# A change to a kernel

A Trainium2 kernel in raw Bass. Each change is traced through the code before it is run; then its result is given, and at the end why.

## The inputs

From the reference program:

~~~python
D_MODEL = 1024
BATCH = 1
SEQ = 256
DEPTH = 2
N_HEADS = 16
QK_NOPE_DIM = 64
QK_ROPE_DIM = 32
QK_DIM = QK_NOPE_DIM + QK_ROPE_DIM
V_HEAD_DIM = 64
Q_LORA_RANK = 384
KV_LORA_RANK = 256
ROPE_THETA = 10000.0
Q_BLOCK = 128
HYENA_WIDTH = 1024
HYENA_ORDER = 2
SHORT_CONV_WIDTH = 3
FILTER_EMB_DIM = 33
FILTER_HIDDEN = 64
DECAY_TARGET = 1e-2
FAST_DECAY_PCT = 0.3
SLOW_DECAY_PCT = 1.5
N_EXPERTS = 16
EC_CAPACITY_FACTOR = 2
EXPERT_FF = 1408
N_BRANCHES = 2
RMS_EPS = 1e-6
COL_Q = 0
COL_KV = COL_Q + Q_LORA_RANK
COL_KROPE = COL_KV + KV_LORA_RANK
COL_HYENA = COL_KROPE + QK_ROPE_DIM
COL_GATE = COL_HYENA + (HYENA_ORDER + 1) * HYENA_WIDTH
IN_COLS = COL_GATE + N_BRANCHES * D_MODEL
kernel_name = "hybrid_mla_hyena_ec_moe_encoder"
~~~

The reference program's inputs, by name, type and shape:

~~~text
x: float32 [1, 256, 1024]
norm1_w: float32 [2, 1024]
w_in: float32 [2, 1024, 5792]
q_a_norm_w: float32 [2, 384]
w_q_b: float32 [2, 384, 1536]
kv_a_norm_w: float32 [2, 256]
w_kv_b: float32 [2, 256, 2048]
q_norm_w: float32 [2, 96]
k_norm_w: float32 [2, 96]
short_conv_w: float32 [2, 3, 3072]
short_conv_b: float32 [2, 3072]
filt_w1: float32 [2, 33, 64]
filt_b1: float32 [2, 64]
filt_freq1: float32 [2, 64]
filt_w2: float32 [2, 64, 64]
filt_b2: float32 [2, 64]
filt_freq2: float32 [2, 64]
filt_w3: float32 [2, 64, 2048]
filt_skip: float32 [2, 2, 1024]
w_attn_branch: float32 [2, 1024, 1024]
w_hyena_branch: float32 [2, 1024, 1024]
w_out: float32 [2, 1024, 1024]
norm2_w: float32 [2, 1024]
router_w: float32 [2, 1024, 16]
expert_w_gate: float32 [2, 16, 1024, 1408]
expert_w_up: float32 [2, 16, 1024, 1408]
expert_w_down: float32 [2, 16, 1408, 1024]
~~~

## The kernel

This version passes the check below. Parts that the changes do not touch are left out, as marked.

~~~python
from contextlib import ExitStack
import concourse.bass as bass
from concourse import mybir
F32 = mybir.dt.float32
ALU = mybir.AluOpType
ACT = mybir.ActivationFunctionType
AX = mybir.AxisListType
ds = bass.ds
P = 128
D, S, DEPTH = 1024, 256, 2
SB, DB = S // P, D // P
NH, NOPE, ROPE, VD = 16, 64, 32, 64
QK = NOPE + ROPE
HALF = ROPE // 2
QR, KVR = 384, 256
LAT = QR + ROPE + KVR
QB, KVB = QR // P, KVR // P
E, FF = 16, 1408
CAP = 2 * S // E
GROUP = P // CAP
NG = E // GROUP
CT = P // CAP
FB = 3
FT = FB * P
NF_TILES = FF // P
TILES = [[FB * j + b for j in range(CT) if FB * j + b < NF_TILES] for b in range(FB)]
QW = [min(FT, FF - FT * j) for j in range(CT)]
# ... lines 28 to 34 stand in the diff
UNIT = DB * 512
NU, RING, RING_UNITS = 17, 5, 14
SLOT_AT = (0, 4096, 9856, 13952, 18176)
SLOT = DB * FF
M1AT = 8192
M2AT = M1AT + DB * LAT
IA = DB + 1
UP_TAIL = 5
A_COLS = IA * FF
GBU = 2 * SLOT - A_COLS
SPARE = 3584
REGION = 12 * 1024 + SPARE + DB * S + 3072
SCR = NF_TILES * D + A_COLS - REGION
# ... lines 48 to 52 left out
C_ID = 0
# ... lines 54 to 57 left out
C_EPS = C_ONES + 1
C_SUM = C_EPS + 1
C_F = C_SUM + E
# ... lines 61 to 63 left out
C_N = C_TRI + P
# ... lines 65 to 71 left out
V_CW = V_KVA + KVB
# ... lines 73 to 76 left out
W_N2, W_RT = 0, DB
EP = 32
W_N = DB + DB * EP
def build(nc, x, vecs, fvecs, qkw_in, consts_in, decay_in, w_lat, w_q_b, units_in,
          filt12, filt3, w_ga, w_gbu, w_down, w_down_last, out):
    with ExitStack() as ctx:
# ... lines 83 to 92 left out
        xnT_t = sb("xnT", DB * S)
        uT_t = region[:, REGION:REGION + 24 * S]
        late = sb("late", FT + 80)
        cst = sb("consts", C_N)
        vec = sb("vec", V_N)
        fvec = sb("fvec", W_N)
        qkw = sb("qkw", 2 * QK)
        small = sb("small", 344)
        ps_t = ctx.enter_context(nc.psum_tensor("ps", [P, 8, 512], F32))
        def bank(b, n=512, off=0, rows=P, row0=0):
            return ps_t[row0:row0 + rows, b, off:off + n]
        ident = cst[:, C_ID:C_ID + P]
        x3 = xt[:, :].rearrange("p (b d) -> p b d", b=SB)
        xnT = xnT_t[:, :].rearrange("p (i s) -> p i s", i=DB)
        xn2 = xnT_t[:, :].rearrange("p (b d) -> p b d", b=SB)
        uT = uT_t[:, :].rearrange("p (c s) -> p c s", s=S)
        aT = aT_t[:, :].rearrange("p (i s) -> p i s", s=S)
# ... lines 110 to 112 left out
        k0 = SB * NH * QK
        k4 = R[:, k0:2 * k0].rearrange("p (b h c) -> p b h c", b=SB, h=NH)
        v_t = R[:, 2 * k0:2 * k0 + SB * D].rearrange("p (b c) -> p b c", b=SB)
# ... lines 116 to 138 left out
        mT = uT_t[:, 2048:4096].rearrange("p (i s) -> p i s", s=S)
        xs = uT_t[:, SCR:SCR + 1024].rearrange("p (i c) -> p i c", i=DB)
        o_sb = uT_t[:, SCR + 1024:SCR + 2048]
        gsel = uT_t[:, SCR + 2048:SCR + 2304].rearrange("p (b c) -> p b c", b=SB)
        gselT = uT_t[:, SCR + 2304:SCR + 2560]
        sil = uT_t[:, SCR + 2560:SCR + 2560 + FT]
# ... lines 145 to 151 stand in the diff
        aff = late[:, FT + 16:FT + 16 + SB * E].rearrange("p (b e) -> p b e", b=SB)
        pos = late[:, FT + 48:FT + 48 + SB * E].rearrange("p (b e) -> p b e", b=SB)
        ones = cst[:, C_ONES:C_ONES + 1]
        n1 = small[:, 0:4]
# ... lines 156 to 164 left out
        n2 = small[:, 278:282]
        lmax = small[:, 282:286]
        kt = small[:, 286:288]
        n2b = small[:, 336:338]
# ... lines 169 to 183 left out
        def unit8(n):
            return unit(n).rearrange("p (i c) -> p i c", i=DB)
        wkv = unit(0).rearrange("p (i c) -> p i c", i=KVB)
        wg_a = (ring[:, GBU:2 * SLOT], region[:, NF_TILES * D:NF_TILES * D + A_COLS])
        wg = [[a[:, i * FF:(i + 1) * FF] for i in range(DB)] for a in wg_a]
        wgbu = ring[:, 0:GBU]
# ... lines 190 to 196 stand in the diff
        qkT_psum qkT_act score_psum max_dve exp_act p_dve pT_psum pT_dve pv_psum oT_act
# ... lines 198 to 204 stand in the diff
        s = {n: sem(n) for n in names}
        x_in = [sem(f"x_in{t}") for t in range(SB)]
        wlat_in = [sem(f"wlat_in{k}") for k in range(2)]
        wd_in = [sem(f"wd_in{b}") for b in range(3)]
        wga_in = [sem(f"wga_in{i}") for i in range(2)]
# ... lines 210 to 213 left out
        def _(sp):
            for L in range(DEPTH):
                def unit_is_used(n):
                    if n == 0:
                        sp.wait_ge(s["kv_psum"], (L + 1) * 8)
                    elif n < 7:
                        sp.wait_ge(s["proj_psum"], L * 24 + 4 * n)
                    elif n < 11:
                        sp.wait_ge(s["gate_psum"], L * 8 + (4 if n < 9 else 8))
# ... lines 223 to 229 stand in the diff
                else:
                    sp.wait_ge(s["post_dve"], L * 4 + FREE)
                    sp.dma_start(vec[:, :], vecs[L]).then_inc(s["vec_in"], 16)
                sp.wait_ge(s["up_done"], L * E + FREE)
                for k in range(2):
                    cols = slice(DB * LAT // 2 * k, DB * LAT // 2 * (k + 1))
                    sp.dma_start(ring[:, M1AT + cols.start:M1AT + cols.stop], w_lat[L, :, cols]).then_inc(wlat_in[k], 16)
                sp.dma_start(unit(1), units_in[L, 1]).then_inc(unit_in[unit_slot(1)], 16)
                sp.dma_start(m2, w_q_b[L].rearrange("(i p) c -> p i c", p=P)).then_inc(s["wqb_in"], 16)
                sp.dma_start(unit(0), units_in[L, 0]).then_inc(unit_in[unit_slot(0)], 16)
                sp.dma_start(qkw[:, :], qkw_in[ds(L, 1), :].to_broadcast([P, 2 * QK])).then_inc(s["qkw_in"], 16)
                if L == 0:
                    sp.dma_start(cst[:, C_F:C_N], consts_in[:, C_F:C_N]).then_inc(s["dft_in"], 16)
                sp.wait_ge(s["xs_dve"], L * NG * 2 + FREE)
                sp.dma_start(fvec[:, :], fvecs[L]).then_inc(s["fvec_in"], 16)
                def load_gate_a(e):
                    sp.dma_start(wg_a[e % 2], w_ga[L * E + e]).then_inc(wga_in[e % 2], 16)
                def load_gate_b_up(e):
                    sp.dma_start(wgbu, w_gbu[L * E + e]).then_inc(s["wgbu_in"], 16)
                def load_gate_a_first(cols):
                    sp.dma_start(wg_a[0][:, cols], w_ga[L * E, :, cols]).then_inc(wga_in[0], 16)
                def load_gate_a_second(c0, c1):
                    cols = slice(c0 - NF_TILES * D, c1 - NF_TILES * D)
# ... lines 253 to 258 stand in the diff
                def load_down(e):
                    sp.dma_start(R[:, 0:NF_TILES * D], w_down[L * E + e]).then_inc(wd_in[0], 16)
                def load_down_block(e, b, arrived):
                    cols = slice(CT * D * b, CT * D * b + len(TILES[b]) * D)
                    sp.dma_start(R[:, cols], w_down[L * E + e, :, cols]).then_inc(arrived, 16)
# ... lines 264 to 269 left out
                for k, (reader, count) in enumerate((("prod_dve", 2), ("prod_dve", 4), ("prod_dve", 4))):
                    sp.wait_ge(s[reader], L * 4 + count)
# ... lines 272 to 274 left out
                load_gate_a_first(slice(UNIT, A_COLS))
                unit_is_used(11)
                unit_is_used(12)
                sp.wait_ge(s["merged_dve"], L * 8 + 3)
                load_gate_b_up(0)
                sp.wait_ge(s["merged_dve"], L * 8 + 6)
                load_gate_a_second(12 * 1024, 12 * 1024 + SPARE)
                unit_is_used(13)
                load_gate_a_first(slice(0, UNIT))
                for b in range(FB):
                    unit_is_used(RING_UNITS + b)
                    load_down_block(0, b, wd_in[0])
                    if b == 0:
                        sp.wait_ge(s["merged_dve"], (L + 1) * 8)
# ... lines 289 to 295 stand in the diff
                        sp.wait_ge(s["gate_h"], L * E + 1)
                        load_gate_a_third(slice(0, 4 * FF), s["wga_third_in"])
                        sp.wait_ge(s["gate_a"], L * E + 1)
                        load_gate_a_third(slice(4 * FF, A_COLS), wga_in[0])
                    elif e < E - 2:
# ... lines 301 to 310 stand in the diff
                    else:
                        for b, (c0, c1) in enumerate(((0, NF_TILES), (NF_TILES, 2 * NF_TILES - 3), (2 * NF_TILES - 3, 2 * NF_TILES))):
                            cols = slice(c0 * HW, c1 * HW)
                            sp.dma_start(R[:, cols], w_down_last[L, :, cols]).then_inc(wd_in[b], 16)
            for k, (rows, cols) in enumerate(((slice(0, S), slice(0, HW)), (slice(0, P), slice(HW, D)), (slice(P, S), slice(HW, D)))):
                sp.wait_ge(s["x_dve"], DEPTH * E * 4 + X_FREE - 2 + k)
                sp.dma_start(out[0, rows, cols].rearrange("(b p) d -> p b d", p=P),
                             x3[:, rows.start // P:rows.stop // P, cols]).then_inc(s["out_done"], 16)
            sp.wait_ge(s["out_done"], 48)
        @block.gpsimd
        def _(pool):
            for L in range(DEPTH):
# ... lines 323 to 334 left out
                pool.drain()
# ... lines 336 to 343 left out
                for it in range(4):
                    pool.wait_ge(s["habs_act"], L * 4 + it + 1)
                    nc.gpsimd.tensor_tensor(habs[:, 0:HW], habs[:, 0:HW], habs[:, HW:2 * HW],
                                            ALU.add).then_inc(s["habs_pool"], 1)
        @block.tensor
        def _(pe):
            mm = nc.tensor.matmul
            tp = nc.tensor.transpose
            def unit_arrived(L, n):
                if n >= RING_UNITS:
                    pe.wait_ge(late_in[n - RING_UNITS], 16 * (L + 1))
                else:
                    pe.wait_ge(unit_in[unit_slot(n)], 16 * (L * UNITS_IN_SLOT[unit_slot(n)] + n // RING + 1))
            for n in ("gate_done", "up_done", "o_psum"):
                pe.sem_inc(s[n], FREE)
            for L in range(DEPTH):
                pe.wait_ge(s["consts_in"], 16)
# ... lines 361 to 420 left out
                pe.wait_ge(s["dft_in"], 16)
                pe.wait_ge(s["filt_in"], 48 * (L + 1))
                mm(bank(7, S), w12[0:33, 0:P], cst[0:33, C_FEAT:C_FEAT + S],
                   start=True, stop=True).then_inc(s["filt_psum"], 1)
                pe.wait_ge(s["wqb_in"], 16 * (L + 1))
                pe.wait_ge(s["latT_dve"], 2 * (L + 1))
                pe.wait_ge(s["latT_act"], L + 1)
                for g in range(6):
# ... lines 429 to 435 left out
                    if g == 1:
                        pe.wait_ge(s["consts_in"], 16)
                        pe.wait_ge(s["sin_act"], 2 * L + 1)
                        mm(bank(7, S), w12[:, 64:64 + P], h1T, start=True, stop=True).then_inc(s["filt_psum"], 1)
# ... lines 440 to 578 left out
                def branch(i, g):
# ... lines 580 to 587 left out
                    elif g == 0:
                        pe.wait_ge(s["merged_dve"], L * 8 + i - 1)
# ... lines 590 to 632 left out
                from_spectrum(3)
                branch(1, 0)
                branch(0, 1)
                branch(1, 1)
# ... lines 637 to 685 stand in the diff
                m.then_inc(s["leftT_psum"], 1)
                pe.wait_ge(s["dft_in"], 16)
                pe.wait_ge(s["picked_dve"], L + 1)
                tri = cst[:, C_TRI:C_TRI + P]
                mm(bank(6, SB * E, S), tri, picked, start=True, stop=False)
                mm(bank(6, E, S + E), ones.to_broadcast([P, P]), picked[:, 0:E], start=False,
# ... lines 692 to 698 stand in the diff
                        for t in range(SB):
                            m = mm(bank(i // 4, P, (i % 4) * P), xn2[:, t, i * P:(i + 1) * P], pick[:, t],
                                   start=t == 0, stop=t == SB - 1)
                        if i % 4 == 3:
                            m.then_inc(s["xs_psum"], 1)
                    for q in range(GROUP):
                        e = g * GROUP + q
                        n = L * E + e
                        def product(b, w, i):
                            for j in range(CT):
                                m = mm(bank(b, QW[j], rows=CAP, row0=CAP * j), xs[:, i, q * CAP:(q + 1) * CAP],
                                       w[i][:, j * FT:j * FT + QW[j]], start=i == 0, stop=i == DB - 1)
                            return m
                        if q % 2 == 0:
                            pe.wait_ge(wga_in[0], L * (8 * E + 16) + 32 * g + 16 * (q // 2) + 32)
                        else:
# ... lines 715 to 720 stand in the diff
                                pe.wait_ge(s["xs_dve"], 2 * (L * NG + g) + i // 4 + 1 + FREE)
                            m = product(2, wg[q % 2], i)
                            if i == 3:
                                m.then_inc(s["gate_h"], 1)
                        m.then_inc(s["gate_done"], 1)
                        pe.wait_ge(s["hid_dve"], n + FREE)
                        product(3, wu[q % 2], 0).then_inc(s["gate_a"], 1)
                        pe.wait_ge(s["wgbu_in"], 16 * (L * E + 1 + e))
                        for i in range(1, DB):
                            if last and q == GROUP - 1 and i == UP_TAIL:
                                pe.wait_ge(s["wu_tail_in"], 16 * (L + 1))
# ... lines 732 to 734 left out
                        for t in range(SB):
                            m = tp(bank(4, P, t * P), gsel[:, t], ident)
                        m.then_inc(s["gselT_psum"], 1)
                        pe.wait_ge(s["hid_dve"], n + 1 + FREE)
                        for b in range(FB):
                            r = CAP * len(TILES[b])
                            m = tp(bank(5, r, b * P), hid_e[0:r, b * P:(b + 1) * P], ident[0:r, 0:r])
# ... lines 742 to 746 left out
                        if last and q == GROUP - 1:
                            last_output(n)
                            return
                        for b in range(FB):
                            for c in range(2):
                                for j in range(len(TILES[b])):
                                    m = mm(bank(c, rows=CAP, row0=CAP * j),
# ... lines 754 to 765 left out
                def to_tokens(n, k, t, c):
                    pe.wait_ge(s["x_dve"], n * 4 + max(k - 1, 0) + X_FREE)
                    mm(bank(6 + k % 2), gselT[:, t * P:(t + 1) * P], o_sb[:, c * 512:(c + 1) * 512],
                       start=True, stop=True).then_inc(s["y2_psum"], 1)
                def last_output(n):
                    def tiles(c, r0, r1):
                        for r in range(r0, r1):
                            b, j = r // CT, r % CT
                            m = mm(bank(c, rows=CAP, row0=CAP * j), hT[:, b * P + CAP * j:b * P + CAP * (j + 1)],
# ... lines 775 to 782 left out
                    for t in range(SB):
                        to_tokens(n, t, t, 0)
                    pe.wait_ge(wd_in[2], 16 * (L + 1))
                    tiles(1, NF_TILES - 3, NF_TILES).then_inc(s["o_psum"], 1)
# ... lines 787 to 795 stand in the diff
            def conv(L, b):
                ch = uT_block(b)
                act.wait_ge(s["proj_psum"], L * 24 + b + 1)
                af(uT[:, ch], bank(b % 2, S), ACT.Identity, bias=vec[:, V_CB + ch:V_CB + ch + 1],
                   scale=vec[:, V_CW + 24 + ch:V_CW + 25 + ch]).then_inc(s["conv_act"], 1)
            def load_sqrt_table():
                af(small[:, 339:340], small[:, 338:339], ACT.Sqrt)
            eps = cst[:, C_EPS:C_EPS + 1]
            act.dma_start(cst[:, 0:C_F], consts_in[:, 0:C_F]).then_inc(s["consts_in"], 16)
            act.dma_start(vec[:, :], vecs[0]).then_inc(s["vec_in"], 16)
            act.wait_ge(s["one_dve"], 1)
            for n in ("sil_act", "o_act"):
                act.sem_inc(s[n], FREE)
            for L in range(DEPTH):
                load_sqrt_table()
                def squares_of_x(t):
# ... lines 812 to 815 left out
                    af(W[:, t * D:(t + 1) * D], x3[:, t], ACT.Square, accum_out=n1[:, t:t + 1])
                squares_of_x(0)
                act.wait_ge(s["vec_in"], 16 * (L + 1))
                for b in (0, 1, 3):
                    act.wait_ge(s["xT_psum"], L * 2 + 1 + b // 2)
                    for i in (2 * b, 2 * b + 1):
                        m = af(xw[:, i], bank(b, S, (i % 2) * S), ACT.Copy, scale=vec[:, V_N1 + i:V_N1 + i + 1])
                    m.then_inc(s["xw_act"], 1)
                squares_of_x(1)
                act.wait_ge(s["consts_in"], 16)
                act.drain()
                af(n1[:, 2:4], n1[:, 0:2], ACT.Sqrt, bias=eps, scale=1.0 / D).then_inc(s["norm1_rms"], 1)
                act.dma_start(w12, filt12[L]).then_inc(s["filt_in"], 16)
                for t in range(SB):
                    act.dma_start(w3[64 * t:64 * (t + 1)], filt3[L]).then_inc(s["filt_in"], 16)
                act.wait_ge(s["lat_psum"], L + 1)
                for t in range(SB):
                    af(uT_t[:, t * KSC:t * KSC + QR], bank(4 + 2 * t, QR), ACT.Square, accum_out=lr[:, t:t + 1])
                    af(uT_t[:, t * KSC + QR:t * KSC + QR + KVR], bank(5 + 2 * t, KVR), ACT.Square,
                       accum_out=lr[:, 2 + t:3 + t])
                act.wait_ge(s["r2_dve"], L + 1)
                act.drain()
# ... lines 838 to 843 left out
                af(latT[:, 3], bank(3, S, S), ACT.Copy, scale=vec[:, V_KVA:V_KVA + 1]).then_inc(s["latT_act"], 1)
                conv(L, 1)
                act.wait_ge(s["arg_dve"], 2 * L + 1)
                af(h1T, rr[:, 2 * S:3 * S], ACT.Sin).then_inc(s["sin_act"], 1)
                qsq_flat = uT_t[:, 3072:6144]
                for g in range(6):
# ... lines 850 to 852 left out
                    af(q_t[:, t, c * 512:(c + 1) * 512], bank((3 + g) % 7), ACT.Copy).then_inc(s["q_act"], 1)
# ... lines 854 to 858 left out
                for t in range(SB):
                    act.wait_ge(s["kv_dve"], L * 8 + 4 * t + 2)
                    af(ksq[:, t], k4[:, t, :, 0:NOPE], ACT.Square).then_inc(s["ksq_act"], 1)
                act.dma_start(decay, decay_in).then_inc(s["decay_in"], 16)
                act.wait_ge(s["qkss_dve"], L + 1)
                af(rqk[:, :], ssqk[:, :], ACT.Sqrt, bias=eps, scale=1.0 / QK).then_inc(s["qkrms_act"], 1)
# ... lines 865 to 867 left out
                for h in range(NH + 1):
                    if h < NH:
                        act.wait_ge(s["qkT_psum"], L * NH + h + 1)
                        af(qkT[0:QK, h % 2], bank(2, rows=QK), ACT.Copy).then_inc(s["qkT_act"], 1)
                        act.wait_ge(s["max_dve"], L * NH + h + 1)
                        for t in range(SB):
                            c = 2 * (h % 2) + t
                            m = af(p_t[:, h % 2, t], bank(3 + h % 2, S, t * S), ACT.Exp, bias=nmax[:, c:c + 1],
                                   accum_out=rsum[:, c:c + 1])
                        m.then_inc(s["exp_act"], 1)
                        conv(L, next(blocks))
                    if h >= 1 and h % 2 == 0:
                        g = h - 1
                        act.wait_ge(s["pv_psum"], L * (NH // 2) + g // 2 + 1)
                        af(aT[:, g // 2], bank(7, S), ACT.Copy).then_inc(s["oT_act"], 1)
                def sigmoids(i, dst, b):
                    act.wait_ge(s["gate_psum"], L * 8 + i + 1)
                    af(dst, bank(b), ACT.Sigmoid).then_inc(s["sig_act"], 1)
                sigmoids(0, sg[0], 2)
                def abs_h(it):
# ... lines 888 to 890 left out
                    af(habs, W[:, 1024 * (it % 2):1024 * (it % 2 + 1)], ACT.Abs).then_inc(s["habs_act"], 1)
                def z_out(it):
                    act.wait_ge(s["zT_psum"], L * 4 + it + 1)
                    for par in range(2):
                        m = af(z_t[:, it % 2, par], bank(par), ACT.Copy)
                    m.then_inc(s["z_act"], 1)
                def odd_filter(it):
                    n, c = it // 2, it % 2
                    for f in range(2):
                        act.wait_ge(s["dft_psum"], L * 8 + 2 * it + f + 1)
                        af(spec[0:NK, n, 2 + f, c * HW:(c + 1) * HW], bank(4 + 2 * f, rows=NK),
                           ACT.Copy).then_inc(s["hodd_act"], 1)
                def odd_z(it):
                    if it >= 1:
                        act.wait_ge(s["prod_dve"], L * 4 + it)
                    for f in range(2):
                        act.wait_ge(s["zf_psum"], L * 8 + 2 * it + f + 1)
                        af(ab[:, 2 + f], bank(2 * f + 1, rows=NK), ACT.Copy).then_inc(s["odd_act"], 1)
# ... lines 909 to 925 left out
                sigmoids(4, sg[4], 7)
                z_out(3)
                sigmoids(5, sg[5], 7)
# ... lines 929 to 963 stand in the diff
                    act.wait_ge(s["hid_dve"], n + FREE)
                    af(sil[:, 0:2 * P], bank(2, 2 * P), ACT.Silu)
                    af(sil[0:ROWS_LAST, 2 * P:FT], bank(2, P, 2 * P, rows=ROWS_LAST),
                       ACT.Silu).then_inc(s["sil_act"], 1)
                    act.wait_ge(s["gselT_psum"], n + 1)
                    af(gselT, bank(4, S), ACT.Copy).then_inc(s["gselT_act"], 1)
                    if last:
# ... lines 971 to 973 left out
                    af(o_sb[:, 0:512], bank(0), ACT.Copy).then_inc(s["o_act"], 1)
                with act.Fori(0, E - 1) as e:
# ... lines 976 to 978 left out
        def _(dve):
            tt, ts, stt = nc.vector.tensor_tensor, nc.vector.tensor_scalar, nc.vector.scalar_tensor_tensor
            recip, copy, reduce = nc.vector.reciprocal, nc.vector.tensor_copy, nc.vector.tensor_reduce
            def conv(L, b):
# ... lines 983 to 987 left out
                dve.drain()
                stt(uT[:, ch, 0:S - 1], bank(pb, S - 1, 1), vec[:, V_CW + 48 + ch:V_CW + 49 + ch],
                    uT[:, ch, 0:S - 1], ALU.mult, ALU.add).then_inc(s["conv_dve"], 1)
            def sine_argument(L, k):
# ... lines 992 to 994 left out
                ts(a, bank(7, S, rows=64), vec[0:64, c:c + 1], vec[0:64, c + 1:c + 2], ALU.add, ALU.mult)
                dve.drain()
                ts(turns, a, 1.0 / TWO_PI, ROUND, ALU.mult, ALU.add)
                dve.drain()
                ts(turns, turns, ROUND, None, ALU.subtract)
                dve.drain()
                src = a
                for part in TWO_PI_PARTS:
                    stt(rest, turns, -part, src, ALU.mult, ALU.add)
                    dve.drain()
                    src = rest
                ts(rest, rest, PI_BELOW, -PI_BELOW, ALU.min, ALU.max).then_inc(s["arg_dve"], 1)
            def rope(T, A, B, cos, sin, swap=None):
# ... lines 1008 to 1010 left out
                dve.drain()
                tt(T[:, :, 0], A[:, :, 0], B[:, :, 0], ALU.subtract)
                tt(T[:, :, 1], A[:, :, 1], B[:, :, 1], ALU.add)
            nc.vector.memset(small[:, 338:339], 1.0).then_inc(s["one_dve"], 1)
# ... lines 1015 to 1017 left out
            for L in range(DEPTH):
                dve.wait_ge(s["vec_in"], 16 * (L + 1))
# ... lines 1020 to 1024 left out
                recip(n1[:, 0:2], n1[:, 2:4]).then_inc(s["r_dve"], 1)
                dve.drain()
# ... lines 1027 to 1035 left out
                dve.drain()
                lr_kt = lr[:, 0:4].rearrange("p (k t) -> p k t", t=SB)
                tt(lr_kt, lr_kt, n1[:, 0:2].unsqueeze(1).to_broadcast([P, 2, SB]), ALU.mult)
                dve.drain()
# ... lines 1040 to 1049 left out
                ts(latT[:, 4], bank(4, S), vec[:, V_KVA + 1:V_KVA + 2], None, ALU.mult).then_inc(s["latT_dve"], 1)
# ... lines 1051 to 1053 left out
                dve.wait_ge(s["qkw_in"], 16 * (L + 1))
                ts(qkw[:, 0:QK], qkw[:, 0:QK], QK ** -0.5, None, ALU.mult).then_inc(s["qkw_scaled"], 1)
                dve.wait_ge(s["consts_in"], 16)
# ... lines 1057 to 1061 left out
                dve.drain()
                reduce(kss, krA2, AX.X, ALU.add)
                dve.drain()
# ... lines 1065 to 1085 left out
                dve.drain()
# ... lines 1087 to 1091 left out
                recip(rqk[:, :], rqk[:, :]).then_inc(s["rqk_dve"], 1)
                dve.drain()
                for t in range(SB):
# ... lines 1095 to 1110 left out
                    dve.drain()
# ... lines 1112 to 1115 left out
                for h in range(NH + 1):
                    g = h - 1
                    if h >= 1:
# ... lines 1119 to 1121 left out
                        dve.drain()
# ... lines 1123 to 1127 left out
                    if h < NH:
                        dve.wait_ge(s["score_psum"], L * NH + h + 1)
                        reduce(nmax[:, 2 * (h % 2):2 * (h % 2) + 2],
                               bank(3 + h % 2).rearrange("p (t k) -> p t k", t=SB), AX.X, ALU.max,
                               negate=True).then_inc(s["max_dve"], 1)
                    if h >= 1:
                        dve.wait_ge(s["pT_psum"], L * NH + g + 1)
                        copy(W[:, 1024 + 512 * (g % 2):1536 + 512 * (g % 2)], bank(5 + g % 2)).then_inc(s["pT_dve"], 1)
                    if h < NH - 1:
                        conv(L, next(blocks))
                def decayed(it):
                    if it == 0:
                        dve.wait_ge(s["decay_in"], 16 * (L + 1))
# ... lines 1141 to 1149 left out
                for it in range(4):
# ... lines 1151 to 1154 left out
                    for f in range(2):
# ... lines 1156 to 1158 left out
                        tt(odd, even, odd, ALU.subtract).then_inc(s["spec_dve"], 1)
                    dve.wait_ge(s["hsum_psum"], L * 4 + it + 1)
                    k = n * DB + 4 * c
                    copy(hsum[:, k:k + 4], bank(2, 4)).then_inc(s["spec_dve"], 1)
                    dve.drain()
                    recip(hinv[:, k:k + 4], hsum[:, k:k + 4])
                    tt(hskip[:, k:k + 4], hsum[:, k:k + 4], vec[:, V_SKIP + k:V_SKIP + k + 4], ALU.mult)
                    dve.drain()
                def sums(it):
                    dve.drain()
                    for f in range(2):
# ... lines 1170 to 1172 left out
                        tt(odd, even, odd, ALU.subtract).then_inc(s["b_dve"], 1)
                def products(it):
# ... lines 1175 to 1178 left out
                    dve.drain()
                    tt(terms[:, :], ab[:, :], filt, ALU.mult)
                    dve.drain()
                    for f in range(2):
                        tt(ab_f[f], ab_f[f], filt_f[1 - f], ALU.mult)
                    dve.drain()
                    tt(terms_f[0], terms_f[0], terms_f[1], ALU.subtract)
                    dve.drain()
                    tt(terms_f[1], ab_f[0], ab_f[1], ALU.add).then_inc(s["prod_dve"], 1)
                def spectrum(it):
                    dve.drain()
                    if it >= 1:
                        dve.wait_ge(s["y_psum"], L * 8 + 2 * it)
                    for par, op in enumerate((ALU.add, ALU.subtract)):
                        m = tt(yf[:, 2 * par:2 * par + 2], terms[:, 0:2], terms[:, 2:4], op)
                    m.then_inc(s["yf_dve"], 1)
                def gate_z(it):
                    n, c = it // 2, it % 2
                    for jj in range(2):
# ... lines 1198 to 1204 left out
                        dve.drain()
# ... lines 1206 to 1226 left out
                for i in range(DB):
                    dve.wait_ge(s["sig_act"], L * 8 + i + 1)
                    dve.wait_ge(s["branch_psum"], L * 8 + i + 1)
                    gm = gm_t[:, i % 2]
# ... lines 1231 to 1262 stand in the diff
                    nc.vector.max(top8, left)
                    dve.drain()
                    m = nc.vector.match_replace(work, top8, left, -1.0)
                    dve.drain()
# ... lines 1267 to 1269 left out
                ts(picked, bank(7, SB * E), 0.0, None, ALU.is_lt).then_inc(s["picked_dve"], 1)
                dve.wait_ge(s["rank_psum"], L + 1)
                dve.drain()
                tt(pos_flat, picked, bank(6, SB * E, S), ALU.mult)
                dve.drain()
                def group(g, last):
                    for t in range(SB):
                        m = tt(pick[:, t].rearrange("p (q c) -> p q c", q=GROUP),
                               cst[:, C_IOTA:C_IOTA + P].rearrange("p (q c) -> p q c", q=GROUP),
                               pos[:, t, ds(g * GROUP, GROUP)].unsqueeze(2).to_broadcast([P, GROUP, CAP]),
                               ALU.is_equal)
                    m.then_inc(s["pick_dve"], 1)
                    for b in range(2):
                        dve.wait_ge(s["xs_psum"], 2 * (L * NG + g) + b + 1)
                        tt(xs[:, 4 * b:4 * b + 4], bank(b).rearrange("p (i c) -> p i c", i=4),
                               fvec[:, W_N2 + 4 * b:W_N2 + 4 * b + 4].unsqueeze(2).to_broadcast([P, 4, P]),
                               ALU.mult).then_inc(s["xs_dve"], 1)
                    for q in range(GROUP):
                        e = g * GROUP + q
                        n = L * E + e
                        for t in range(SB):
                            m = ts(gsel[:, t], cst[:, C_IOTA:C_IOTA + P], pos[:, t, ds(e, 1)],
                                   aff[:, t, ds(e, 1)], ALU.is_equal, ALU.mult)
                        m.then_inc(s["gsel_dve"], 1)
                        dve.wait_ge(s["sil_act"], n + 1 + FREE)
                        dve.wait_ge(s["up_done"], n + 1 + FREE)
                        tt(hid_e[:, 0:2 * P], sil[:, 0:2 * P], bank(3, 2 * P), ALU.mult)
                        tt(hid_e[0:ROWS_LAST, 2 * P:FT], sil[0:ROWS_LAST, 2 * P:FT],
                           bank(3, P, 2 * P, rows=ROWS_LAST), ALU.mult).then_inc(s["hid_dve"], 1)
                        dve.wait_ge(s["hT_psum"], n + 1)
                        copy(hT[:, 0:2 * P + ROWS_LAST], bank(5, 2 * P + ROWS_LAST)).then_inc(s["hT_dve"], 1)
                        for k in range(4):
                            t, c = k // 2, k % 2
                            if last and q == GROUP - 1:
                                t, c = c, t
                            if k == (2 if last and q == GROUP - 1 else 0):
                                dve.wait_ge(s["o_psum"], n + 1 + FREE)
                                copy(o_sb[:, 512:1024], bank(1)).then_inc(s["o_dve"], 1)
                            dve.wait_ge(s["y2_psum"], n * 4 + k + 1)
                            xc = x3[:, t, c * 512:(c + 1) * 512]
                            tt(xc, xc, bank(6 + k % 2), ALU.add).then_inc(s["x_dve"], 1)
# ... lines 1311 to 1350 left out
def kernel(**inputs):
# ... lines 1352 to 1355 left out
    def cols(v):
# ... lines 1357 to 1411 left out
~~~

## The check

Each version is built for the chip and then run in the instruction-level simulator with its race detector on. The run must end, and the outputs must be finite and agree with the reference within bounds. A version can fail by a data race, a semaphore race, a deadlock, NaN or inf, wrong values, a read of memory that it has not written, or a refusal by the build. The simulator fills memory that was never written with NaN and refuses most reads of bytes that still belong to an earlier tile.

## Change 1, to the kernel above

~~~diff
--- before.py
+++ after.py
@@ -28,7 +28,7 @@
 ROWS_LAST = CAP * len(TILES[FB - 1])
 NF = 384
 HW = 512
-WARM = 4
+WARM = 5
 EPS = 1e-6
 FREE = 1
 X_FREE = 3
@@ -145,7 +145,7 @@
         hid_e = sil
         pick = uT_t[:, SCR + 2560 + FT:SCR + 2816 + FT].rearrange("p (b c) -> p b c", b=SB)
         hT = late[:, 0:FT]
-        lgT = o_sb[:, 0:S]
+        lgT = o_sb[:, 3 * S:4 * S]
         work = o_sb[0:E, S:2 * S]
         picked = o_sb[:, 2 * S:2 * S + SB * E]
         top8 = late[0:E, FT:FT + 8]
@@ -190,7 +190,7 @@
         wu = [[a[:, DB * FF:A_COLS]] + [ring[:, i * FF:(i + 1) * FF] for i in range(DB - 1)] for a in wg_a]
         wd = R[:, 0:NF_TILES * D].rearrange("p (r d) -> p r d", r=NF_TILES)
         wd_last = R[:, 0:NF_TILES * D].rearrange("p (c r d) -> p c r d", c=2, r=NF_TILES)
-        names = """one_dve consts_in dft_in vec_in fvec_in qkw_in filt_in decay_in wqb_in wgbu_in wga_third_in wu_tail_in out_done
+        names = """one_dve consts_in dft_in vec_in fvec_in qkw_in filt_in decay_in wqb_in wgbu_in wga_third_in wga_last_in wu_tail_in out_done
         norm1_rms r_dve r2_dve xT_psum xw_dve xw_act r_psum xnT_dve lat_psum lat_rms lat_ready latT_psum latT_dve latT_act
         filt_psum arg_dve sin_act q_psum q_act kv_psum kv_dve ksq_act qkss_dve qkrms_act qw_pool kw_pool rqk_dve qkr_pool qkw_scaled qk_ready
         proj_psum conv_act conv_dve
@@ -198,7 +198,7 @@
         f3_psum h_dve habs_act habs_pool dft_psum hsum_psum hodd_act spec_dve
         zT_psum z_act zf_psum odd_act b_dve prod_dve yf_dve y_psum post_dve
         gate_psum branch_psum sig_act merged_dve
-        wout_psum xmid_dve norm2_rms xn2_act xn2T_psum xn2T_dve xn2T_act lgT_psum lgT_dve lg_psum lmax_dve lexp_act
+        wout_psum xmid_dve n2_dve norm2_rms xn2_act xn2T_psum xn2T_dve xn2T_act lgT_psum lgT_dve lg_psum lmax_dve lexp_act
         aff_dve affT_psum left_dve leftT_psum picked_dve rank_psum
         pick_dve xs_psum xs_dve gsel_dve gselT_psum gselT_act gate_h gate_a gate_done up_done sil_act hid_dve hT_psum hT_dve
         o_half_psum o_psum o_act o_dve y2_psum x_dve""".split()
@@ -223,7 +223,7 @@
                     elif n < 15:
                         sp.wait_ge(s["branch_psum"], L * 8 + (4 if n < 13 else 8))
                     else:
-                        sp.wait_ge(s["wout_psum"], L * 4 + 2 * (n - 14))
+                        sp.wait_ge(s["wout_psum"], L * 4 + (3 if n == 15 else 4))
                 if L == 0:
                     for t in range(SB):
                         sp.dma_start(x3[:, t], x[0, t * P:(t + 1) * P]).then_inc(x_in[t], 16)
@@ -253,6 +253,8 @@
                     sp.dma_start(region[:, c0:c1], w_ga[L * E + 1, :, cols]).then_inc(wga_in[1], 16)
                 def load_gate_a_third(cols, arrived):
                     sp.dma_start(wg_a[0][:, cols], w_ga[L * E + 2, :, cols]).then_inc(arrived, 16)
+                def load_gate_a_last(cols, arrived):
+                    sp.dma_start(wg_a[1][:, cols], w_ga[L * E + E - 1, :, cols]).then_inc(arrived, 16)
                 def load_gate_b_up_last(e):
                     for cols, arrived in ((slice(0, (UP_TAIL - 1) * FF), "wgbu_in"), (slice((UP_TAIL - 1) * FF, GBU), "wu_tail_in")):
                         sp.dma_start(wgbu[:, cols], w_gbu[L * E + e, :, cols]).then_inc(s[arrived], 16)
@@ -289,7 +291,7 @@
                         load_gate_a_second(REGION - 3072, REGION + 2048)
                 load_gate_a_second(NF_TILES * D, 12 * 1024)
                 load_gate_a_second(REGION + 2048, REGION + SCR)
-                sp.wait_ge(s["lgT_psum"], L + 1)
+                sp.wait_ge(s["lgT_psum"], (L + 1) * SB)
                 load_gate_a_second(12 * 1024 + SPARE, REGION - 3072)
                 for e in range(1, E):
                     if e == 1:
@@ -301,10 +303,12 @@
                         sp.wait_ge(s["gate_a"], L * E + e)
                         load_gate_a(e + 1)
                     elif e == E - 1:
-                        sp.wait_ge(s["gate_a"], L * E + e - 1)
-                        load_gate_a(e)
+                        load_gate_a_last(slice(2 * FF, A_COLS), wga_in[1])
                     sp.wait_ge(s["up_done"], L * E + e + FREE)
                     (load_gate_b_up if e < E - 1 else load_gate_b_up_last)(e)
+                    if e == E - 2:
+                        sp.wait_ge(s["gate_a"], L * E + e)
+                        load_gate_a_last(slice(0, 2 * FF), s["wga_last_in"])
                     sp.wait_ge(s["o_psum"], L * E + e + FREE)
                     if e < E - 1:
                         load_down(e)
@@ -637,49 +641,62 @@
                 for i in range(2, DB):
                     branch(i, 0)
                     branch(i, 1)
-                def x_transposed(c):
-                    for t in range(SB):
-                        pe.wait_ge(s["xmid_dve"], L * 4 + 2 * c + t + 1)
-                        for b in (2 * c, 2 * c + 1):
-                            for i in (2 * b, 2 * b + 1):
-                                m = tp(bank(b, P, i % 2 * S + t * P), x3[:, t, i * P:(i + 1) * P], ident)
-                            if t == 1:
-                                m.then_inc(s["xn2T_psum"], 1)
+                def w_out(t, c, k0, k1):
+                    if t == 0 and k0 == 0:
+                        unit_arrived(L, 15 + c)
+                    for k in range(k0, k1):
+                        if t == 0 and c == 0 and k == DB - 1:
+                            pe.wait_ge(s["merged_dve"], (L + 1) * 8)
+                        m = mm(bank(4 + 2 * t + c), mT[:, k, t * P:(t + 1) * P], unit8(15 + c)[:, k],
+                               start=k == 0, stop=k == DB - 1)
+                    if k1 == DB:
+                        m.then_inc(s["wout_psum"], 1)
+                def x_transposed(t, c):
+                    pe.wait_ge(s["xmid_dve"], L * 4 + 2 * t + c + 1)
+                    for b in (2 * c, 2 * c + 1):
+                        for i in (2 * b, 2 * b + 1):
+                            m = tp(bank(b, P, i % 2 * S + t * P), x3[:, t, i * P:(i + 1) * P], ident)
+                        m.then_inc(s["xn2T_psum"], 1)
+                def logits_by_k(t):
+                    for i in range(DB):
+                        if i % 4 == 0:
+                            pe.wait_ge(s["xn2T_dve"], 4 * L + 2 * t + 1 + i // 4)
+                            pe.wait_ge(s["xn2T_act"], 4 * L + 2 * t + 1 + i // 4)
+                        m = mm(bank(4, P, t * P, rows=EP, row0=EP * (i % 4)),
+                               fvec[:, W_RT + i * EP:W_RT + (i + 1) * EP], aT[:, i, t * P:(t + 1) * P],
+                               start=i < 4, stop=i >= 4)
+                    m.then_inc(s["lgT_psum"], 1)
+                def logits(t):
+                    pe.wait_ge(s["lgT_dve"], 2 * L + t + 1)
+                    mm(bank(5 + t, E, t * E), lgT[:, t * P:(t + 1) * P], cst[:, C_SUM:C_SUM + E],
+                       start=True, stop=True).then_inc(s["lg_psum"], 1)
                 pe.wait_ge(s["merged_dve"], L * 8 + 7)
-                for c in range(2):
-                    n = 15 + c
-                    unit_arrived(L, n)
-                    for t in range(SB):
-                        if c and t:
-                            x_transposed(0)
-                        for k in range(DB):
-                            if c == 0 and t == 0 and k == DB - 1:
-                                pe.wait_ge(s["merged_dve"], (L + 1) * 8)
-                            m = mm(bank(4 + 2 * c + t), mT[:, k, t * P:(t + 1) * P], unit8(n)[:, k],
-                                   start=k == 0, stop=k == DB - 1)
-                        m.then_inc(s["wout_psum"], 1)
-                x_transposed(1)
+                pe.wait_ge(s["consts_in"], 16)
+                w_out(0, 0, 0, DB)
+                w_out(0, 1, 0, DB)
+                w_out(1, 0, 0, DB)
+                x_transposed(0, 0)
+                x_transposed(0, 1)
+                w_out(1, 1, 0, 3)
                 pe.wait_ge(s["fvec_in"], 16 * (L + 1))
-                for i in range(DB):
-                    if i % 4 == 0:
-                        pe.wait_ge(s["xn2T_dve"], 2 * L + 1 + i // 4)
-                        pe.wait_ge(s["xn2T_act"], 2 * L + 1 + i // 4)
-                    m = mm(bank(4, S, rows=EP, row0=EP * (i % 4)), fvec[:, W_RT + i * EP:W_RT + (i + 1) * EP], aT[:, i],
-                           start=i < 4, stop=i >= 4)
-                m.then_inc(s["lgT_psum"], 1)
-                pe.wait_ge(s["consts_in"], 16)
-                pe.wait_ge(s["lgT_dve"], L + 1)
-                for t in range(SB):
-                    m = mm(bank(5, E, t * E), lgT[:, t * P:(t + 1) * P], cst[:, C_SUM:C_SUM + E], start=True, stop=True)
-                m.then_inc(s["lg_psum"], 1)
-                pe.wait_ge(s["aff_dve"], L + 1)
+                logits_by_k(0)
+                x_transposed(1, 0)
+                w_out(1, 1, 3, 6)
+                logits(0)
+                w_out(1, 1, 6, DB)
+                x_transposed(1, 1)
+                logits_by_k(1)
+                logits(1)
+                def warm(count):
+                    for _ in range(count):
+                        mm(bank(0, S), ident, x3[:, 0, 0:S], start=True, stop=True)
+                warm(2)
+                pe.wait_ge(s["aff_dve"], (L + 1) * SB)
                 for t in range(SB):
                     m = tp(bank(6, P, t * P, rows=E), aff[:, t], ident)
                 m.then_inc(s["affT_psum"], 1)
                 pe.wait_ge(s["consts_in"], 16)
-                pe.wait_ge(s["xn2_act"], L + 1)
-                for _ in range(WARM):
-                    mm(bank(0, S), ident, xn2[:, 0, 0:S], start=True, stop=True)
+                warm(WARM)
                 pe.wait_ge(s["left_dve"], L + 1)
                 for t in range(SB):
                     m = tp(bank(7, E, t * E), work[:, t * P:(t + 1) * P], ident[0:E, 0:E])
@@ -692,7 +709,7 @@
                    stop=True).then_inc(s["rank_psum"], 1)
                 def group(g, last):
                     pe.wait_ge(s["pick_dve"], L * NG + g + 1)
-                    pe.wait_ge(s["xn2_act"], L + 1)
+                    pe.wait_ge(s["xn2_act"], (L + 1) * SB)
                     pe.wait_ge(s["o_act"], L * E + g * GROUP + FREE)
                     pe.wait_ge(s["o_dve"], L * E + g * GROUP + FREE)
                     for i in range(DB):
@@ -715,6 +732,8 @@
                             pe.wait_ge(wga_in[1], L * (8 * E + 64) + 32 * g + 16 * (q // 2) + 80)
                         if q == 2:
                             pe.wait_ge(s["wga_third_in"], 16 * (L + 1))
+                        if last and q == GROUP - 1:
+                            pe.wait_ge(s["wga_last_in"], 16 * (L + 1))
                         pe.wait_ge(s["sil_act"], n + FREE)
                         for i in range(DB):
                             if q == 0 and i % 4 == 0:
@@ -787,9 +806,8 @@
                     pe.wait_ge(s["o_dve"], n + 1 + FREE)
                     for t in range(SB):
                         to_tokens(n, SB + t, t, 1)
-                with pe.Fori(0, NG - 1) as g:
-                    group(g, False)
-                group(NG - 1, True)
+                for g in range(NG):
+                    group(g, g == NG - 1)
         @block.scalar
         def _(act):
             af = nc.scalar.activation
@@ -929,35 +947,46 @@
                 odd_z(3)
                 for i in range(6, DB):
                     sigmoids(i, sg[i], 7)
-                def squares(c):
-                    act.wait_ge(s["xmid_dve"], L * 4 + 2 * c + 2)
-                    for t in range(SB):
-                        af(xnT_t[:, t * HW:(t + 1) * HW], x3[:, t, c * HW:(c + 1) * HW], ACT.Square,
-                           accum_out=(n2, n2b)[c][:, t:t + 1])
+                def squares(t, c):
+                    act.wait_ge(s["xmid_dve"], L * 4 + 2 * t + c + 1)
+                    af(xnT_t[:, D + c * HW:D + (c + 1) * HW], x3[:, t, c * HW:(c + 1) * HW], ACT.Square,
+                       accum_out=(n2, n2b)[c][:, t:t + 1])
                     act.drain()
-                def scaled_copies(b):
-                    act.wait_ge(s["xn2T_psum"], L * 4 + b + 1)
+                def mean_of_first(t):
+                    af(n2[:, 2 + t:3 + t], n2[:, t:t + 1], ACT.Identity, bias=eps, scale=1.0 / D)
+                    act.drain()
+                def root(t):
+                    af(n2[:, 2 + t:3 + t], n2b[:, t:t + 1], ACT.Sqrt, bias=n2[:, 2 + t:3 + t],
+                       scale=1.0 / D).then_inc(s["norm2_rms"], 1)
+                def scaled_copies(t, b):
+                    act.wait_ge(s["xn2T_psum"], L * 8 + 4 * t + b + 1)
                     for i in (2 * b, 2 * b + 1):
-                        m = af(aT[:, i], bank(b, S, (i % 2) * S), ACT.Copy, scale=fvec[:, W_N2 + i:W_N2 + i + 1])
+                        m = af(aT[:, i, t * P:(t + 1) * P], bank(b, P, (i % 2) * S + t * P), ACT.Copy,
+                               scale=fvec[:, W_N2 + i:W_N2 + i + 1])
                     m.then_inc(s["xn2T_act"], 1)
+                def normed(t):
+                    act.wait_ge(s["n2_dve"], L * SB + t + 1)
+                    af(xn2[:, t], x3[:, t], ACT.Copy, scale=n2[:, t:t + 1]).then_inc(s["xn2_act"], 1)
                 load_sqrt_table()
-                squares(0)
+                squares(0, 0)
                 act.wait_ge(s["fvec_in"], 16 * (L + 1))
-                af(n2[:, 2:4], n2[:, 0:2], ACT.Identity, bias=eps, scale=1.0 / D)
-                scaled_copies(1)
-                scaled_copies(3)
-                squares(1)
+                mean_of_first(0)
+                squares(0, 1)
+                root(0)
+                scaled_copies(0, 1)
+                scaled_copies(0, 3)
+                normed(0)
+                squares(1, 0)
+                mean_of_first(1)
+                scaled_copies(1, 1)
+                squares(1, 1)
+                root(1)
+                scaled_copies(1, 3)
                 for t in range(SB):
-                    m = af(n2[:, 2 + t:3 + t], n2b[:, t:t + 1], ACT.Sqrt, bias=n2[:, 2 + t:3 + t], scale=1.0 / D)
-                m.then_inc(s["norm2_rms"], 1)
-                act.wait_ge(s["lmax_dve"], L + 1)
-                for t in range(SB):
-                    m = af(aff[:, t], bank(5, E, t * E), ACT.Exp, bias=lmax[:, t:t + 1],
-                           scale=n2[:, t:t + 1], accum_out=lmax[:, 2 + t:3 + t])
-                m.then_inc(s["lexp_act"], 1)
-                for t in range(SB):
-                    m = af(xn2[:, t], x3[:, t], ACT.Copy, scale=n2[:, t:t + 1])
-                m.then_inc(s["xn2_act"], 1)
+                    act.wait_ge(s["lmax_dve"], L * SB + t + 1)
+                    af(aff[:, t], bank(5 + t, E, t * E), ACT.Exp, bias=lmax[:, t:t + 1],
+                       scale=n2[:, t:t + 1], accum_out=lmax[:, 2 + t:3 + t]).then_inc(s["lexp_act"], 1)
+                normed(1)
                 def expert(e, last):
                     n = L * E + e
                     act.wait_ge(s["gate_done"], n + 1 + FREE)
@@ -1231,32 +1260,50 @@
                     tt(gm, sg[i], bank(2 * (i % 2) + 1), ALU.mult)
                     dve.drain()
                     tt(mT[:, i], gm[:, 0:S], gm[:, S:2 * S], ALU.add).then_inc(s["merged_dve"], 1)
-                for k in range(4):
-                    c, t = k // 2, k % 2
+                def x_mid(k):
+                    t, c = k // 2, k % 2
                     dve.wait_ge(s["wout_psum"], L * 4 + k + 1)
                     xc = x3[:, t, c * 512:(c + 1) * 512]
                     tt(xc, xc, bank(4 + k), ALU.add).then_inc(s["xmid_dve"], 1)
+                def scaled_copies(t, b):
+                    dve.wait_ge(s["xn2T_psum"], L * 8 + 4 * t + b + 1)
+                    for i in (2 * b, 2 * b + 1):
+                        m = ts(aT[:, i, t * P:(t + 1) * P], bank(b, P, (i % 2) * S + t * P),
+                               fvec[:, W_N2 + i:W_N2 + i + 1], None, ALU.mult)
+                    m.then_inc(s["xn2T_dve"], 1)
+                def logits_by_k(t):
+                    dve.wait_ge(s["lgT_psum"], L * SB + t + 1)
+                    copy(lgT[:, t * P:(t + 1) * P], bank(4, P, t * P)).then_inc(s["lgT_dve"], 1)
+                def inverse_norm(t):
+                    dve.wait_ge(s["norm2_rms"], L * SB + t + 1)
+                    recip(n2[:, t:t + 1], n2[:, 2 + t:3 + t]).then_inc(s["n2_dve"], 1)
+                def largest(t):
+                    dve.wait_ge(s["lg_psum"], L * SB + t + 1)
+                    reduce(lmax[:, t:t + 1], bank(5 + t, E, t * E), AX.X, ALU.max, negate=True)
+                    dve.drain()
+                    tt(lmax[:, t:t + 1], lmax[:, t:t + 1], n2[:, t:t + 1], ALU.mult).then_inc(s["lmax_dve"], 1)
+                def affinities(t):
+                    dve.wait_ge(s["lexp_act"], L * SB + t + 1)
+                    recip(lmax[:, 2 + t:3 + t], lmax[:, 2 + t:3 + t])
+                    dve.drain()
+                    ts(aff[:, t], aff[:, t], lmax[:, 2 + t:3 + t], None, ALU.mult).then_inc(s["aff_dve"], 1)
                 dve.wait_ge(s["fvec_in"], 16 * (L + 1))
-                for b in (0, 2):
-                    dve.wait_ge(s["xn2T_psum"], L * 4 + b + 1)
-                    for i in (2 * b, 2 * b + 1):
-                        m = ts(aT[:, i], bank(b, S, (i % 2) * S), fvec[:, W_N2 + i:W_N2 + i + 1], None, ALU.mult)
-                    m.then_inc(s["xn2T_dve"], 1)
-                dve.wait_ge(s["lgT_psum"], L + 1)
-                copy(lgT, bank(4, S)).then_inc(s["lgT_dve"], 1)
-                dve.wait_ge(s["norm2_rms"], L + 1)
-                recip(n2[:, 0:2], n2[:, 2:4])
-                dve.wait_ge(s["lg_psum"], L + 1)
-                reduce(lmax[:, 0:2], bank(5, SB * E).rearrange("p (t e) -> p t e", t=SB), AX.X, ALU.max,
-                       negate=True)
-                dve.drain()
-                tt(lmax[:, 0:2], lmax[:, 0:2], n2[:, 0:2], ALU.mult).then_inc(s["lmax_dve"], 1)
-                dve.wait_ge(s["lexp_act"], L + 1)
-                recip(lmax[:, 2:4], lmax[:, 2:4])
-                dve.drain()
-                for t in range(SB):
-                    m = ts(aff[:, t], aff[:, t], lmax[:, 2 + t:3 + t], None, ALU.mult)
-                m.then_inc(s["aff_dve"], 1)
+                x_mid(0)
+                x_mid(1)
+                x_mid(2)
+                scaled_copies(0, 0)
+                scaled_copies(0, 2)
+                inverse_norm(0)
+                logits_by_k(0)
+                scaled_copies(1, 0)
+                largest(0)
+                x_mid(3)
+                scaled_copies(1, 2)
+                inverse_norm(1)
+                logits_by_k(1)
+                largest(1)
+                affinities(0)
+                affinities(1)
                 dve.wait_ge(s["affT_psum"], L + 1)
                 left = bank(6, S, rows=E)
                 for _ in range(CAP // 8):
~~~

### Trace

1. Hunks in order:
 - `WARM` goes from 4 to 5.
 - `lgT` moves from `o_sb[:, 0:S]` to `o_sb[:, 3 * S:4 * S]`.
 - Semaphores `wga_last_in` and `n2_dve` are new.
 - `unit_is_used` gets a new `wout_psum` count for unit 15.
 - `load_gate_a_last` splits expert 15's gate load in two.
 - SP waits `lgT_psum` at `(L + 1) * SB`.
 - PE: `w_out`, `x_transposed`, `logits_by_k` and `logits` work per token half `t`, in banks 0 to 7; `warm` writes bank 0.
 - `xn2_act` becomes 2 per layer, PE waits `wga_last_in`, and PE's `Fori` becomes a Python loop.
 - ACT and DVE: norm, scaled copies, softmax and `x_mid` go per half.

2. `lgT`. `SCR` = 11264 + 12672 - 20992 = 2944, so `o_sb` is `uT_t` 3968..4992, while `mT` is 2048..4096. The old `lgT` (3968..4224) covers `mT[:, 7, 128:256]`, which `w_out(1, 1, 6, DB)` now reads after DVE's first `lgT` copy. Does the new one? It is 4736..4992: clear of `mT`, of `work` (4224..4480), of `picked` (4480..4512) and of `gsel` (from 4992). The gate loads stop at `REGION + SCR`. DVE's copy follows `lgT_psum`, hence all earlier PE reads and `merged_dve` 8. Experts write `o_sb` only after PE has passed `logits(1)`.

3. `w_out` counts. The order is (t,c) = (0,0), (0,1), (1,0), (1,1), raising `wout_psum` to 1, 2, 3, 4. Unit 15 (c=0) is last read at 3 and unit 16 at 4, which matches `3 if n == 15 else 4`. Bank 4+2t+c equals `bank(4 + k)` in `x_mid(k)` with t=k//2, c=k%2. `mT` cells 2048..2944 are overwritten only after `unit_is_used(16)`, at count 4. `unit_arrived` runs on the first use of each c.

4. Transposes. `x_transposed(0, 0)` needs `xmid_dve` 1 and writes banks 0 and 1; (0,1) needs 2 and writes banks 2 and 3. `xn2T_psum` reaches 1..4 for t=0 and 5..8 for t=1, as `L * 8 + 4 * t + b + 1` asks. Can (1,0) write bank 0 or 1 while t=0 is being copied? `logits_by_k(0)` stands before it and waits `xn2T_dve` and `xn2T_act` at 4L+2, so all four copies are complete. For t=1, i=0 asks 4L+3 and i=4 asks 4L+4; DVE's copies run (0,0), (0,2), (1,0), (1,2) and ACT's (0,1), (0,3), (1,1), (1,3). Counts and blocks agree.

5. Banks 4 to 7. `logits_by_k(0)` writes bank 4 after `xmid_dve` 1. Its second round could meet DVE's copy of the first, but `logits(0)` comes earlier on PE and waits `lgT_dve` 2L+1. Its starts for i<4 fall in four quadrants; the Trainium skill's PSUM page says a start clears bits, not data, over bank × quadrant, so the finished t=0 columns survive. The group held open in bank 7 shares that bank with nothing. `logits(0)` takes bank 5 after `xmid_dve` 2, and `logits(1)` bank 6 after 3. `affT` into bank 6 waits `aff_dve` 2 per layer, which lies behind both exps. Bank 7's last sigmoid lies behind `merged_dve` 8.

6. `warm(2)` writes bank 0. Its last reader is DVE's `scaled_copies(1, 0)`, covered by `logits_by_k(1)`. The operand is now `x3[:, 0, 0:S]`, written by `x_mid(0)` and awaited; the next writer of `x3` follows `y2_psum`, later on PE. The removed `xn2_act` wait protected only the former operand, and `group` still waits `(L + 1) * SB` before reading `xn2`.

7. Norm on ACT. `squares` scratch is now `xnT_t[:, 1024:2048]`, the place of `xn2[:, 1]`, while `normed(0)` writes 0..1023. Could `squares(1, *)` spoil `xn2[:, 0]`? The ranges are disjoint, and `normed(1)` follows drained squares. Each `accum_out` is drained before its reader; `mean_of_first` drains before `root` uses `n2[:, 2+t]` as bias. DVE's recip overwrites `n2[:, t]` after `norm2_rms`, so after the drained read of that sum. `normed(t)` waits `n2_dve`. ACT writing `n2[:, 1]` beside DVE writing `n2[:, 0]` touches different bytes.

8. Softmax on DVE and ACT. In `largest(t)` a drain separates reduce and multiply, and lies after the recip of `n2`. Exp(t) waits `lmax_dve` L*2+t+1 and reads column t. `affinities(t)` waits `lexp_act`, with a drain between recip and its use as scalar. The Trainium skill's Vector page warns that a same-engine statistic used as the next scalar is read stale; each such pair here has a drain between. `largest(1)` writes column 1 while exp(0) reads column 0.

9. Is there a cycle among the waits?
 - PE issues three `w_out`s; DVE does `x_mid` 0..2; both t=0 transposes follow.
 - ACT reaches `root(0)` on `xmid_dve` 2, then copies banks 1 and 3; DVE copies 0 and 2, then meets `inverse_norm(0)`.
 - PE does `logits_by_k(0)`, and DVE its copy. PE's `x_transposed(1, 0)` needs `xmid_dve` 3, already given; `logits(0)` needs `lgT_dve` 1.
 - `x_mid(3)` needs `wout_psum` 4, which PE issues after `logits(0)` without needing DVE further.
 - `x_transposed(1, 1)` needs `xmid_dve` 4; ACT's `root(1)` needs the same; then `inverse_norm(1)`, `lgT_psum` 2 and `lg_psum` 2 follow. Every wait has an earlier source.

10. Gate loads. `wga_in[1]` gets five loads before expert 1 (80), then one for each odd expert from 3. The last is `slice(2 * FF, A_COLS)`, so the total stays 192 = 8*16+64. At e=14 SP waits `gate_a` L*E+14, so experts 0..13 have finished with `wg_a[1]`, including its ninth block; the second piece follows at e=15 on the same queue, behind that wait. Expert 13's arrival has been awaited by then, so no other DMA shares the count. PE waits `wga_last_in` 16*(L+1) only for q=3 of the last group, before the products. The pieces 0..2FF and 2FF..A_COLS cover the tile.

11. `aT` gets its new halves only after `xn2T_psum`, so PE has passed the branches. SP overwrites the region that its `lgT_psum` wait guards at `(L + 1) * SB`, after both halves' reads. The aliases in lines 116 to 138 are left out, so `aT`'s address is not confirmed here.

12. The Python loop on PE calls `group` with integers, a form already used for `NG - 1`; `ds` is absent from its printed lines. The DVE and ACT expert counts do not change.

13. No fault was met. The riskiest new access is DVE's early `lgT` write while `mT` is still read; `lgT = o_sb[:, 3 * S:4 * S]` keeps it clear, and the reuse of bank 4 is closed by `pe.wait_ge(s["lgT_dve"], 2 * L + t + 1)`. The forecast is a pass, with the residual risk in the unprinted aliases.

Verdict before the run: it passes the check (chance of passing: 87 in 100).

### Result

The version passed the check. It also gave the right result on a Trainium2 chip.

## Why change 1 passed

A near version failed with a data race:

~~~text
PsumBankConflict: PSUM bank conflict (core 0): PE WRITE(ps) and the earlier Activation READ(ps) both use PSUM bank 5, partitions 0-31, and nothing orders them: the earlier instruction is Activation instruction #179 and engine PE is only synchronized with Activation instructions through #178.
Prior Instruction I-6966 : ACT Activation wait:S[lmax_dve]>=1 out=[dt.float32@late_set+400:[[464, 128], [1, 16]], dt.float32@small_set+284:[[344, 128], [1, 1]]] in=[dt.float32@ps_set+2560:[[4096, 128], [1, 16]], dt.float32@small_set+282:[[344, 128], [1, 1]], dt.float32@small_set+278:[[344, 128], [1, 1]], 0] func=ActivationFunctionType.Exp  update:S[lexp_act]++1
[cut]
~~~

From that version to this one (the hunks that bear on the fault; 4 others are left out):

~~~diff
--- before.py
+++ after.py
@@ -146,5 +146,5 @@
         pick = uT_t[:, SCR + 2560 + FT:SCR + 2816 + FT].rearrange("p (b c) -> p b c", b=SB)
         hT = late[:, 0:FT]
-        lgT = o_sb[:, 0:S]
+        lgT = o_sb[:, 3 * S:4 * S]
         work = o_sb[0:E, S:2 * S]
         picked = o_sb[:, 2 * S:2 * S + SB * E]
@@ -665,5 +669,5 @@
                 def logits(t):
                     pe.wait_ge(s["lgT_dve"], 2 * L + t + 1)
-                    mm(bank(5, E, t * E), lgT[:, t * P:(t + 1) * P], cst[:, C_SUM:C_SUM + E],
+                    mm(bank(5 + t, E, t * E), lgT[:, t * P:(t + 1) * P], cst[:, C_SUM:C_SUM + E],
                        start=True, stop=True).then_inc(s["lg_psum"], 1)
                 pe.wait_ge(s["merged_dve"], L * 8 + 7)
@@ -979,5 +985,5 @@
                 for t in range(SB):
                     act.wait_ge(s["lmax_dve"], L * SB + t + 1)
-                    af(aff[:, t], bank(5, E, t * E), ACT.Exp, bias=lmax[:, t:t + 1],
+                    af(aff[:, t], bank(5 + t, E, t * E), ACT.Exp, bias=lmax[:, t:t + 1],
                        scale=n2[:, t:t + 1], accum_out=lmax[:, 2 + t:3 + t]).then_inc(s["lexp_act"], 1)
                 normed(1)
@@ -1274,5 +1280,5 @@
                 def largest(t):
                     dve.wait_ge(s["lg_psum"], L * SB + t + 1)
-                    reduce(lmax[:, t:t + 1], bank(5, E, t * E), AX.X, ALU.max, negate=True)
+                    reduce(lmax[:, t:t + 1], bank(5 + t, E, t * E), AX.X, ALU.max, negate=True)
                     dve.drain()
                     tt(lmax[:, t:t + 1], lmax[:, t:t + 1], n2[:, t:t + 1], ALU.mult).then_inc(s["lmax_dve"], 1)
~~~

The weakest place is PE's `logits(1)`, issued before PE waits for anything ACT does with the first half's logits. PE's only wait there is `lgT_dve`; its first wait that lies behind `exp(0)` is `aff_dve`, further down. ACT's `Exp` for t=0 starts at `lmax_dve` 1 and may still be reading when `logits(1)` writes.

`bank(5 + t, E, t * E)` in the matmul, in `largest` and in the `Exp` keeps them apart: t=0 uses bank 5, t=1 bank 6. Bank 6 last held `w_out(1, 0)`; `x_mid(2)` read it, and PE has waited `xmid_dve` 3.

The near version used `bank(5, E, t * E)` in all three places. The columns were disjoint, but the message names PE's write and ACT's read on bank 5, partitions 0-31, with PE synchronized only through Activation #178. The printed prior instruction waits `lmax_dve>=1`, reads `ps_set+2560` (5 × 512, bank 5) and updates `lexp_act`: it is the t=0 `Exp`. The message prints no PE instruction; by the printed code it is `logits(1)`, the only PE write to bank 5 after `logits(0)` and before the `aff_dve` wait. DVE's read in `largest(0)` is not the pair, since `x_mid(3)` follows it and PE waits `xmid_dve` 4 first.

The deciding rule, in the message and the Trainium skill's PSUM page, is that engines must be ordered per bank and quadrant; disjoint columns do not help.

The trace in hindsight. Step 5 decided it by placing `logits(0)` in bank 5 and `logits(1)` in bank 6, but it tested `logits(1)` there only against `x_mid`; its check against the exps was for `affT`. No step asked whether ACT's t=0 `Exp` could overlap `logits(1)`, so the main risk was passed unnamed.

Step 2 closed a real hazard: the near version's `lgT` began at 3968, over `mT[:, 7, 128:256]` (3968..4096), which `w_out(1, 1, 6, DB)` reads after `lgT_dve` 1. Its message does not show that fault, and no version with that fault alone was run.

No step's conclusion is false, but step 11 named the wrong lines: line 109 already uses `aT_t`, so its definition stands in the left-out lines 83 to 92, not 116 to 138. The pass leaves no conflict there in the run.

To carry over. When a shared reduction is split into halves that run interleaved, check whether the second half's matmul writes a PSUM bank that another engine still reads for the first half; disjoint columns in one bank and quadrant do not separate them.
